# A change to a kernel

A Trainium2 kernel in Tile for eight cores. Each change is traced through the code before it is run; then its result is given, and at the end why.

## The inputs

From the reference program:

~~~python
D_MODEL = 1024
BATCH = 1
SEQ = 1024
DEPTH = 1
MEM_LEN = 256
LN_EPS = 1e-5
DN_ALPHA = (2.0 * DEPTH) ** 0.25
DN_BETA = (8.0 * DEPTH) ** -0.25
DIL_GROUPS = ((128, 1), (512, 4), (2048, 16))
N_DIL_GROUPS = 3
DIL_HEADS = 4
DIL_HEAD_DIM = 128
DIL_WIDTH = DIL_HEADS * DIL_HEAD_DIM
DIL_GROUP_COLS = N_DIL_GROUPS * DIL_HEADS * DIL_HEAD_DIM
DIL_QKV_COLS = 3 * DIL_GROUP_COLS
DIL_BLOCK = 128
REL_BUCKETS = 32
REL_MAX_DIST = 2048
HG_HEADS = 4
HG_DK = 128
HG_DV = 128
HG_WIDTH = HG_HEADS * HG_DV
HG_COLS = 4 * HG_WIDTH
HG_I_OFF = DIL_QKV_COLS + HG_WIDTH
HG_CHUNK = 64
MEM_HEADS = 4
MEM_HEAD_DIM = 128
MEM_WIDTH = MEM_HEADS * MEM_HEAD_DIM
N_BRANCHES = 3
GATE_COLS = N_BRANCHES * D_MODEL
IN_COLS = DIL_QKV_COLS + HG_COLS + MEM_WIDTH + GATE_COLS
IN_SPLITS = (DIL_QKV_COLS, DIL_QKV_COLS + HG_COLS, DIL_QKV_COLS + HG_COLS + MEM_WIDTH)
PEER_HEADS = 8
PEER_N_KEYS = 128
PEER_N_EXPERTS = PEER_N_KEYS * PEER_N_KEYS
PEER_DHALF = 128
PEER_DKEY = 2 * PEER_DHALF
def setup_float32(seed: int = 0) -> dict:
    key = jax.random.key(0)
    ks = jax.random.split(key, 18)
    f32 = jnp.float32
    def nrm(k, shape, scale):
        return jax.random.normal(k, shape, f32) * scale
    col_scale = np.ones((IN_COLS,), np.float32)
    col_scale[2 * DIL_GROUP_COLS:3 * DIL_GROUP_COLS] = DN_BETA
    col_scale[HG_I_OFF:HG_I_OFF + HG_WIDTH] = DN_BETA
    mem_scale = np.concatenate([np.ones((MEM_WIDTH,)), np.full((MEM_WIDTH,), DN_BETA)]).astype(np.float32)
    d_inv = D_MODEL ** -0.5
    return {
        'x': nrm(ks[0], (BATCH, SEQ, D_MODEL), 1.0),
        'mem': nrm(ks[1], (BATCH, MEM_LEN, D_MODEL), 1.0),
        'w_in': nrm(ks[2], (DEPTH, D_MODEL, IN_COLS), d_inv) * jnp.asarray(col_scale),
        'b_gate': nrm(ks[3], (DEPTH, GATE_COLS), 0.1),
        'w_mem_kv': nrm(ks[4], (DEPTH, D_MODEL, 2 * MEM_WIDTH), d_inv) * jnp.asarray(mem_scale),
        'rel_bias': nrm(ks[5], (REL_BUCKETS, N_DIL_GROUPS * DIL_HEADS), 0.3),
        'hgrn_lb': nrm(ks[6], (DEPTH + 1, HG_HEADS * HG_DK), 0.1),
        'hgrn_norm_w': 1.0 + nrm(ks[7], (DEPTH, HG_WIDTH), 0.05),
        'w_branch': nrm(ks[8], (DEPTH, N_BRANCHES, DIL_WIDTH, D_MODEL), DIL_WIDTH ** -0.5 * DN_BETA),
        'w_out': nrm(ks[9], (DEPTH, D_MODEL, D_MODEL), d_inv * DN_BETA),
        'ln1_g': 1.0 + nrm(ks[10], (DEPTH, D_MODEL), 0.05),
        'ln1_b': nrm(ks[11], (DEPTH, D_MODEL), 0.02),
        'w_peer_q': nrm(ks[12], (DEPTH, D_MODEL, PEER_HEADS * PEER_DKEY), d_inv),
        'peer_sub_keys': nrm(ks[13], (DEPTH, PEER_HEADS, 2, PEER_N_KEYS, PEER_DHALF), PEER_DHALF ** -0.5),
        'peer_u': nrm(ks[14], (DEPTH, PEER_N_EXPERTS, D_MODEL), d_inv),
        'peer_v': nrm(ks[15], (DEPTH, PEER_N_EXPERTS, D_MODEL), DN_BETA),
        'ln2_g': 1.0 + nrm(ks[16], (DEPTH, D_MODEL), 0.05),
        'ln2_b': nrm(ks[17], (DEPTH, D_MODEL), 0.02),
    }
def setup_float32(seed=0):
    import zlib
    import numpy as np
    out = dict(_drawn_inputs(seed))
    spreads = {}
    factors = {'b_gate': 3.343, 'rel_bias': 3.58, 'hgrn_norm_w': 3.003, 'ln2_b': 2.881}
    for name, (base, spread) in spreads.items():
        noise = np.random.default_rng([zlib.crc32(name.encode()), seed]).standard_normal(out[name].shape)
        drawn = base * np.exp(spread * noise) if base else spread * noise
        out[name] = __import__('jax').numpy.asarray(drawn.astype(out[name].dtype))
    for name, factor in factors.items():
        out[name] = (out[name] * factor).astype(out[name].dtype)
    return out
def setup_inputs():
    return {k: jnp.asarray(v).astype(jnp.bfloat16) for k, v in setup_float32(0).items()}
~~~

## The kernel

This version passes the check below. Parts that the changes do not touch are left out, as marked.

~~~python
import math
from contextlib import ExitStack
import numpy as np
import ml_dtypes
# ... lines 5 to 10 stand in the diff
F32 = mybir.dt.float32
I32 = mybir.dt.int32
X = mybir.AxisListType.X
ds = bass.ds
ALL = [list(range(8))]
ALPHA = 2.0 ** 0.25
EPS = 1e-5
NEG = -1e30
SCALE = 128 ** -0.5
# ... lines 20 to 41 left out
def _consts():
    p = np.arange(128)
    ident = np.eye(128)
    flip = np.eye(128)[::-1]
    hmask = (p[:, None] // 64 == p[None, :] // 64) & (p[None, :] >= p[:, None])
    iota = np.broadcast_to(p[None, :], (128, 128))
    ones = np.full((128, 128), 1.0 / 128)
    return np.concatenate([ident, flip, hmask, iota, ones], 1).astype(ml_dtypes.bfloat16)
def kernel(tc, ins, outs):
# ... lines 51 to 58 stand in the diff
    flag_d = nc.inline_tensor(np.repeat(np.array([[0.0], [1.0]], np.float32), 128, 1), name="halfflag")
    sel6_d = nc.inline_tensor(np.repeat(np.eye(6), 128, 1).astype(ml_dtypes.bfloat16), name="sel6")
    code = np.concatenate([np.arange(128), [16 * a + b for a in range(4) for b in range(16)], [16 * a + b for a in range(4, 16) for b in range(4)]])
    codes_d = nc.inline_tensor(code.astype(np.int32)[None], name="codes")
    neg_d = nc.inline_tensor(np.full((1, 3456), NEG).astype(ml_dtypes.bfloat16), name="negrow")
    wv_d = nc.dram_tensor("wvec_scratch", [2, 9 * 384], BF)
# ... lines 65 to 71 stand in the diff
        ident, flip, hmaskc, iota, ones = (cst[:, i * 128:(i + 1) * 128] for i in range(5))
        mhalf = P0.tile([128, 1], F32, name="mhalf")
        V.memset(mhalf[:], -0.5)
        epst = P0.tile([128, 1], F32, name="epst")
        V.memset(epst[:], EPS)
        codes = P0.tile([128, 240], I32, name="codes")
# ... lines 78 to 81 left out
        def layer_norm(pool, t, gi, out, r=slice(0, 128), act=False):
            st = pool.tile([128, 2, 6], F32, name="ln_st")
            mv = pool.tile([128, 2], F32, name="ln_mv")
            rs = pool.tile([128, 1], F32, name="ln_rs")
            for i in range(2):
                V.bn_stats(out=st[r, i], in_=t[r, i * 512:(i + 1) * 512])
            V.bn_aggr(out=mv[r], in_=st[r].rearrange("p a b -> p (a b)"))
            if act:
                S.activation(rs[r], mv[r, 1:2], AF.Sqrt, bias=epst[r])
                V.reciprocal(rs[r], rs[r])
            else:
                G.tensor_scalar(rs[r], mv[r, 1:2], EPS, None, op0=A.add)
                G.tensor_tensor(rs[r], rs[r], mhalf[r], op=A.pow)
            V.scalar_tensor_tensor(t[r], t[r], mv[r, 0:1], gi[r, 0], op0=A.subtract, op1=A.mult)
            V.scalar_tensor_tensor(out[r], t[r], rs[r], gi[r, 1], op0=A.mult, op1=A.add)
        def load_ln(n):
            lnp = P0.tile([128, 2, 1024], BF, name="lnp")
            for i in range(2):
                SY.dma_start(out=lnp[:, i], in_=ins[n + ("_g", "_b")[i]][0].partition_broadcast(128))
            return lnp
        val = P0.tile([128, 8, 2, 16], F32, name="val")
        PM = ExitStack()
        pm = PM.enter_context(tc.sbuf_pool(name="PM", bufs=1))
        gates = pm.tile([128, 3072], BF, name="gates", tag="gates")
        bg = pm.tile([6, 512], BF, name="bg")
        sel6 = pm.tile([6, 6, 128], BF, name="sel6")
        xtown = pm.tile([128, 8, 128], BF, name="xtown")
        R1 = pm.tile([128, 8, 384], BF, name="R1")
        P1 = ExitStack()
        p1 = P1.enter_context(tc.sbuf_pool(name="P1", bufs=1, side="right"))
        st = P1.enter_context(tc.sbuf_pool(name="ST", bufs=2, side="right"))
        PS = ExitStack()
        pp = PS.enter_context(tc.psum_pool(name="pp", bufs=2))
        pt = PS.enter_context(tc.psum_pool(name="pt", bufs=1))
# ... lines 116 to 128 stand in the diff
            return WG[g][:, :, i]
        def load_w(n):
            src, col = blocks[n][2:]
# ... lines 132 to 138 stand in the diff
        SY.dma_start(out=cst[:], in_=consts_d[:, :])
        onehot = p1.tile([33, 9 * 384], BF, name="onehot", tag="S1")
        relc = p1.tile([33, 3], BF, name="relc")
        V.memset(relc[:], NEG)
        G.dma_start(out=relc[0:32, :], in_=ins["rel_bias"].rearrange("r (g h) -> r g h", h=4)[:, :, ds(head, 1)].squeeze(2))
        flag = p1.tile([128, 1], F32, name="flag")
        G.dma_start(out=flag[:], in_=flag_d[ds(j, 1), :].rearrange("o p -> p o"))
        lbt = p1.tile([128, 2], BF, name="lbt")
        G.dma_start(out=lbt[:], in_=ins["hgrn_lb"][:, ds(head * 128, 128)].rearrange("l p -> p l"))
        nw = p1.tile([128, 1], BF, name="nw")
        G.dma_start(out=nw[:], in_=ins["hgrn_norm_w"][:, ds(head * 128, 128)].rearrange("l p -> p l"))
        G.dma_start(out=wv_d[0:1, :], in_=neg_d[:, :])
        ntp = [0]
        def transpose8(dst, src, evac):
            pool, name = ((pt, "tp"), (po, "o"), (pf, "f"))[ntp[0] % 3]
            ntp[0] += 1
# ... lines 155 to 177 stand in the diff
            T.matmul(ps[:, i:i + 1], onehot[:, i * 128:(i + 1) * 128], relc[:, g:g + 1], start=True, stop=True)
        wcol = p1.tile([128, 27], BF, name="wcol")
        V.tensor_copy(wcol[:], ps[:, 0:27])
        tp = pl.tile([128, 8, 128], BF, name="tpw", tag="L")
        T.transpose(tp[0:27, 0], wcol[:], ident)
        wrow = p1.tile([27, 128], BF, name="wrow")
        V.tensor_copy(wrow[:], tp[0:27, 0])
        G.dma_start(out=wv_d[1, :].rearrange("(a c) -> a c", c=128), in_=wrow[:])
        BT = p1.tile([128, 9, 256], BF, name="BT")
        wvA = bass.AP(tensor=wv_d[:, :].tensor, offset=0, ap=[[9 * 384, 2], [1, 128], [384, 9], [1, 128]])
        wvB = bass.AP(tensor=wv_d[:, :].tensor, offset=9 * 384 + 128, ap=[[1, 128], [384, 9], [1, 128]])
        G.dma_start(out=BT[:, :, 0:128], in_=wvA[ds(j, 1)].squeeze(0))
        G.dma_start(out=BT[:, :, 128:256], in_=wvB)
        ms_tiles = []
        for a in range(2):
# ... lines 193 to 238 stand in the diff
        VM = p1.tile([128, 2, 128], BF, name="VM")
        ps = pp.tile([128, 512], F32, name="acc")
        for k in range(8):
            T.matmul(ps[:, 0:256], wb("mk")[:, k], mT[:, k], start=(k == 0), stop=(k == 7))
        V.tensor_copy(KM[:], ps[:, 0:256])
        for a in range(2):
            ps = pp.tile([128, 512], F32, name="acc")
# ... lines 246 to 252 stand in the diff
            ps = pp.tile([128, 512], F32, name="acc")
            T.matmul(ps[:], sel6[:, c], bg[:], start=True, stop=False)
            for k in range(8):
                T.matmul(ps[:], xtown[:, k], wgt[:, k], start=False, stop=(k == 7))
            S.activation(gates[:, c * 512:(c + 1) * 512], ps[:], AF.Tanh, scale=0.5)
        def filler8(dst, src, evac):
            tp = pf.tile([128, 8, 128], BF, name="f")
            for k in range(8):
                T.transpose(tp[:, k], src[:, k * 128:(k + 1) * 128], ident)
            evac(dst, tp[:])
        uT = [P0.tile([128, 8, 512], BF, name=f"uT{i}", tag=f"W{i}") for i in range(4)]
        def load_u(e):
# ... lines 265 to 281 stand in the diff
            Pm = st.tile([128, 1408], BF, name="Pm")
            V.tensor_reduce(nm[:, 0:1], LA[:], axis=X, op=A.max)
            V.tensor_reduce(nm[:, 1:2], LB[:], axis=X, op=A.max)
            V.tensor_reduce(nm[:, 2:3], LC[:, 0:128], axis=X, op=A.max)
            V.tensor_reduce(nm[:, 3:4], nm[:, 0:3], axis=X, op=A.max, negate=True)
            V.tensor_reduce(nm[:, 4:5], LC[:, 128:384], axis=X, op=A.max, negate=True)
            S.activation(Pm[:, 0:512], LA[:], AF.Exp, bias=nm[:, 3:4], accum_out=zs[:, 0:1])
            S.activation(Pm[:, 512:1024], LB[:], AF.Exp, bias=nm[:, 3:4], accum_out=zs[:, 1:2])
            S.activation(Pm[:, 1024:1152], LC[:, 0:128], AF.Exp, bias=nm[:, 3:4], accum_out=zs[:, 2:3])
            S.activation(Pm[:, 1152:1408], LC[:, 128:384], AF.Exp, bias=nm[:, 4:5], accum_out=zs[:, 4:5])
            V.tensor_reduce(zs[:, 3:4], zs[:, 0:3], axis=X, op=A.add)
            V.reciprocal(zs[:, 3:5], zs[:, 3:5])
            V.tensor_scalar(Pm[:, 0:1152], Pm[:, 0:1152], zs[:, 3:4], None, op0=A.mult)
            V.tensor_scalar(Pm[:, 1152:1408], Pm[:, 1152:1408], zs[:, 4:5], None, op0=A.mult)
            PT = st.tile([128, 11, 128], BF, name="PT", bufs=1)
            for c0, n in ((0, 8), (8, 3)):
                tp = pt.tile([128, 8, 128], BF, name="tp")
                for c in range(n):
# ... lines 300 to 370 stand in the diff
            load_u(e)
        attention(1)
        for e in range(5, 8):
# ... lines 374 to 383 stand in the diff
        qe = p1.tile([128, 512], BF, name="qe")
        ke = p1.tile([128, 512], BF, name="ke")
        qa = p1.tile([128, 512], BF, name="qa")
        kl = p1.tile([128, 512], BF, name="kl")
# ... lines 388 to 399 stand in the diff
        e4 = p1.tile([128, 8, 64], F32, name="e4", tag="ht", bufs=3)
        S.activation(e4[:], aB[:], AF.Exp)
        V.tensor_tensor(qa[:], flat(e4[:]), qn[:], op=A.mult)
# ... lines 403 to 421 stand in the diff
            T.matmul(ps[:, ks], ke[:, ks], qe[:, ks], start=True, stop=True)
        V.copy_predicated(scm[:], hm[:].unsqueeze(1).to_broadcast([128, 4, 128]), ps[:].rearrange("p (a c) -> p a c", a=4))
# ... lines 424 to 430 stand in the diff
                if n < 7:
                    new = p1.tile([128, 128], F32, name="state", bufs=3)
                    V.scalar_tensor_tensor(new[:], state[:], dec[:, n:n + 1], up[:, c * 128:(c + 1) * 128], op0=A.mult, op1=A.add)
                    state = new
        attention(3)
        for e in range(12, 16):
            load_u(e)
        for hh in range(2):
            kt_ = st.tile([128, 1024], BF, name="kst", tag="xs", bufs=4)
            SY.dma_start(out=kt_[:].rearrange("p (a d) -> p a d", a=8), in_=ins["peer_sub_keys"][0].rearrange("h p n d -> n (h p) d")[:, hh * 8:(hh + 1) * 8])
            filler8(keysT[:, hh * 8:(hh + 1) * 8], kt_, V.tensor_copy)
        oT = pp.tile([128, 512], F32, name="acc")
        for kt in range(4):
            ks = slice(kt * 128, (kt + 1) * 128)
            T.matmul(oT[:, ks], iB[:, kt], scm[:, kt], start=True, stop=False)
            for c in range(2):
                n = 2 * kt + c
                T.matmul(oT[:, n * 64:(n + 1) * 64], sbf[:, n], qa[:, n * 64:(n + 1) * 64], start=False, stop=(c == 1))
        sq = p1.tile([128, 512], BF, name="sq", tag="klA")
        S.activation(sq[:], oT[:], AF.Square)
        ps = pp.tile([128, 512], F32, name="acc")
        T.matmul(ps[:], ones, sq[:], start=True, stop=True)
        rs = p1.tile([128, 512], F32, name="rs", tag="ht", bufs=3)
        S.activation(rs[:], ps[:], AF.Ln, bias=epst[:])
        S.activation(rs[:], rs[:], AF.Exp, scale=-0.5)
        gs = p1.tile([128, 512], F32, name="gs", tag="ht", bufs=3)
# ... lines 457 to 467 stand in the diff
        wout = [chunk([128, 8, 512], ins["w_out"][0].rearrange("(k p) d -> p k d", p=128)[:, :, dh * 512:(dh + 1) * 512]) for dh in range(2)]
# ... lines 469 to 475 stand in the diff
        for dh in range(2):
            sl = slice(dh * 512, (dh + 1) * 512)
            m0, m1 = mt[:, 2 * dh], mt[:, 2 * dh + 1]
            for g in range(3):
                ps = pp.tile([128, 512], F32, name="acc")
                for h in range(4):
                    T.matmul(ps[:], R1s[:, h, g], wbr[g][:, h, sl], start=(h == 0), stop=(h == 3))
                V.scalar_tensor_tensor(m0 if g == 0 else m1, gates[:, g * 1024 + dh * 512:g * 1024 + (dh + 1) * 512], 1.0, ps[:], op0=A.add, op1=A.mult)
                if g == 1:
                    V.tensor_tensor(m0, m0, m1, op=A.add)
                if g == 2:
                    V.tensor_tensor(mg[:, sl], m0, m1, op=A.add)
            tp = pt.tile([128, 8, 128], BF, name="tp")
            for k in range(4):
                T.transpose(tp[:, k], mg[:, (dh * 4 + k) * 128:(dh * 4 + k + 1) * 128], ident)
            S.mul(mgT[:, dh * 4:dh * 4 + 4], tp[:, 0:4], 0.5)
        res = pm.tile([128, 1024], F32, name="res", tag="mt")
        lst = pm.tile([128, 2, 6], F32, name="lst")
        mv = pm.tile([128, 2], F32, name="mv")
        rs1 = pm.tile([128, 1], F32, name="rs1")
        for dh in range(2):
            sl = slice(dh * 512, (dh + 1) * 512)
            ps = pp.tile([128, 512], F32, name="acc")
            for k in range(8):
                T.matmul(ps[:], mgT[:, k], wout[dh][:, k], start=(k == 0), stop=(k == 7))
            V.scalar_tensor_tensor(res[:, sl], xown[:, sl], ALPHA, ps[:], op0=A.mult, op1=A.add)
            V.bn_stats(out=lst[:, dh], in_=res[:, sl])
        V.bn_aggr(out=mv[:], in_=lst[:].rearrange("p a b -> p (a b)"))
        G.tensor_scalar(rs1[:], mv[:, 1:2], EPS, None, op0=A.add)
        G.tensor_tensor(rs1[:], rs1[:], mhalf[:], op=A.pow)
        hbf = pm.tile([128, 1024], BF, name="hbf", tag="mg")
        halves = [slice(dh * 512, (dh + 1) * 512) for dh in range(2)]
        for sl in halves:
            V.scalar_tensor_tensor(res[:, sl], res[:, sl], mv[:, 0:1], ln1[:, 0, sl], op0=A.subtract, op1=A.mult)
        for dh, sl in enumerate(halves):
            V.scalar_tensor_tensor(hbf[:, sl], res[:, sl], rs1[:], ln1[:, 1, sl], op0=A.mult, op1=A.add)
            tp = pt.tile([128, 8, 128], BF, name="tp")
            for k in range(4):
                T.transpose(tp[:, k], hbf[:, (dh * 4 + k) * 128:(dh * 4 + k + 1) * 128], ident)
            (S.copy if dh == 0 else V.tensor_copy)(hT[:, dh * 4:dh * 4 + 4], tp[:, 0:4])
        qT = pm.tile([128, 2, 16, 128], BF, name="qT", tag="gates")
        sc = pm.tile([128, 16, 128], F32, name="sc", tag="mt")
        wqv = ins["w_peer_q"][0].rearrange("(k p) c -> p k c", p=128)
        for q4 in range(4):
            wq = chunk([128, 8, 512], wqv[:, :, q4 * 512:(q4 + 1) * 512])
            ps = pp.tile([128, 512], F32, name="acc")
# ... lines 522 to 525 left out
            S.copy(qh, ps[:])
            V.tensor_tensor(ql, ps[:], qh, op=A.subtract)
# ... lines 528 to 539 left out
        V.scalar_tensor_tensor(hres[:], res[:], rs1[:], ln1[:, 1], op0=A.mult, op1=A.add)
# ... lines 541 to 543 left out
        P2 = top.enter_context(tc.sbuf_pool(name="P2", bufs=1, reuse_waits="tile"))
        pg = top.enter_context(tc.psum_pool(name="pg", bufs=2, reuse_waits="tile"))
        pt2 = top.enter_context(tc.psum_pool(name="pt2", bufs=2, reuse_waits="tile"))
        pa = top.enter_context(tc.psum_pool(name="pa", bufs=4, reuse_waits="tile"))
# ... lines 548 to 551 left out
        with tc.collective(replica_groups=ALL, shared_outs=[hTa[:]], sems=1) as cc:
            (recv,) = cc.sems
            cc.remote_dma_broadcast_einops(hTa[:], hT[:].rearrange("p k s -> p (k s)"), remote_sem=recv, repeat="R p f -> S p R f")
            cc.wait_inc(recv, 16, acquire=[hTa[:]])
# ... lines 556 to 558 left out
        V.tensor_tensor(cand[:, :, 0:64].rearrange("p h (a b) -> p h a b", a=4),
                        val[:, :, 0, 0:4].unsqueeze(3).to_broadcast([128, 8, 4, 16]),
                        val[:, :, 1:2, :].to_broadcast([128, 8, 4, 16]), op=A.add)
        V.tensor_tensor(cand[:, :, 64:112].rearrange("p h (a b) -> p h a b", a=12),
                        val[:, :, 0, 4:16].unsqueeze(3).to_broadcast([128, 8, 12, 4]),
                        val[:, :, 1:2, 0:4].to_broadcast([128, 8, 12, 4]), op=A.add)
# ... lines 565 to 575 left out
        V.tensor_tensor(gt[:], topv[:], topv[:, :, 0:1].to_broadcast([128, 8, 16]), op=A.subtract)
# ... lines 577 to 586 left out
        for p in range(2):
# ... lines 588 to 590 left out
            V.tensor_tensor(eq[:].rearrange("p (h k) a -> p h k a", h=8), eq[:].rearrange("p (h k) a -> p h k a", h=8),
                            il[:, :, p:p + 1, :].to_broadcast([128, 8, 16, 16]), op=A.mult)
            for n in (8, 4, 2):
                V.tensor_tensor(eq[:, :, 0:n], eq[:, :, 0:n], eq[:, :, n:2 * n], op=A.add)
            V.tensor_tensor(sel[:, p], eq[:, :, 0], eq[:, :, 1], op=A.add)
# ... lines 596 to 598 left out
        def u_block(e, halves=(0, 1)):
            for th_ in halves:
                ps = pa.tile([128, 512], F32, name="u")
# ... lines 602 to 604 left out
        def g_group(i):
            pc, t8 = divmod(i, 4)
            t0 = i * 8
            oab = P2.tile([128, 2, 8, 128], BF, name="oab", tag="ob", bufs=3)
# ... lines 609 to 613 left out
            V.tensor_tensor(vw(ob), vw(ob), bc(2), op=A.mult)
            for half in range(2):
# ... lines 616 to 619 left out
                dst = Gs[:, pc].rearrange("p c (i s) -> p s (c i)", s=32)[:, s0:s0 + 4, :]
                S.copy(dst, ps[:])
            if t8 == 3:
                with tc.collective(replica_groups=ALL, shared_outs=[Gr[:, pc]], sems=1) as cc:
                    (recv,) = cc.sems
                    cc.remote_dma_broadcast_einops(Gr[:, pc], Gs[:, pc], remote_sem=recv, rearrange="R p S f -> S p R f")
                    cc.wait_inc(recv, 16, acquire=[Gr[:, pc]])
        with tc.manual_schedule(engines={mybir.EngineType.PE, mybir.EngineType.Activation}):
            for e in range(5):
                u_block(e)
            S.activation(gt[:], gt[:], AF.Exp)
            for e in range(5, 7):
                u_block(e)
            V.tensor_reduce(gz[:], gt[:], axis=X, op=A.add)
            V.reciprocal(gz[:], gz[:])
            V.tensor_tensor(sel[:, 2].rearrange("p (h k) -> p h k", h=8), gt[:], gz[:].unsqueeze(2).to_broadcast([128, 8, 16]), op=A.mult)
            tp = pt2.tile([128, 8, 128], BF, name="tp2")
            for i in range(3):
                T.transpose(tp[:, i], sel[:, i], ident)
            V.tensor_copy(selT[:], tp[:, 0:3].unsqueeze(3).to_broadcast([128, 3, 128, 2]))
# ... lines 640 to 645 left out
        for pc in range(4):
            for e in range(0, 16, 4):
                ga = GA[:, e:e + 4, pc]
                V.tensor_tensor(ga, ga, Gr[:, pc].rearrange("p r (e s) -> p e r s", s=32)[:, e:e + 4], op=A.mult)
        pv = ins["peer_v"][0].rearrange("(e p) d -> p e d", p=128)
        for i in range(4):
            if i >= 2:
                vv.append(P0.tile([128, 4, 1024], BF, name=f"vv{i}", tag=f"W{i - 2}"))
            SY.dma_start(out=vv[i][:], in_=pv[:, i * 4:(i + 1) * 4, :])
        fin = P2.tile([128, 1024], F32, name="fin", tag="fin")
        fo = P2.tile([128, 1024], BF, name="fo", tag="ff")
        fa = P2.tile([128, 8, 1024], BF, name="fa", tag="sB")
        ros = []
        def finish_piece(pc):
            rows = slice(pc * 32, (pc + 1) * 32)
            ro = ros[pc]
            tp = pt2.tile([128, 8, 128], BF, name="tp2")
            for d in range(8):
                T.transpose(tp[rows, d], ro[:, d], ident)
            V.scalar_tensor_tensor(fin[rows], hres[rows], ALPHA, tp[rows].rearrange("p d c -> p (d c)"), op0=A.mult, op1=A.add)
            layer_norm(P2, fin, ln2, fo[:], rows, act=True)
        def gather(rows):
            with tc.collective(replica_groups=ALL, shared_outs=[fa[rows]], sems=1) as cc:
# ... lines 669 to 675 stand in the diff
                ro = P2.tile([128, 8, 32], BF, name="ro", bufs=3)
                for d2 in range(4):
                    ps = pa.tile([128, 512], F32, name="u")
                    for d1 in range(2):
                        dc = slice((d2 * 2 + d1) * 128, (d2 * 2 + d1 + 1) * 128)
                        for e in range(16):
                            T.matmul(ps[:, d1 * 256:(d1 + 1) * 256], vv[e // 4][:, e % 4, dc], GA[:, e, pc].rearrange("p r s -> p (r s)"), start=(e == 0), stop=(e == 15))
                    (V.tensor_copy if d2 % 2 else S.copy)(pr[:].rearrange("p r d s -> p d r s")[:, d2 * 2:d2 * 2 + 2], ps[:].rearrange("p (d r s) -> p d r s", d=2, r=8))
                    if pc and d2 == 1:
                        finish_piece(pc - 1)
                mesh.tile_mesh_einops_device(tc, ro[:].rearrange("p d s -> p (d s)"), pr[:].rearrange("p r d s -> p r (d s)"), reduce="R p S f -> S p f", op=A.add, replica_groups=ALL)
                ros.append(ro)
# ... lines 688 to 691 left out
~~~

## The check

Each version is built for the chip and then run in the instruction-level simulator with its race detector on. The run must end, and the outputs must be finite and agree with the reference within bounds. A version can fail by a data race, a semaphore race, a deadlock, NaN or inf, wrong values, a read of memory that it has not written, or a refusal by the build. The simulator fills memory that was never written with NaN and refuses most reads of bytes that still belong to an earlier tile. Tile gives a tile its slot at its first write; tiles of one tag take their slots in the order in which the code first writes them, while other ready work may be reordered; a deadlock over slots is found when the kernel is built. The race detector takes semaphore waits and drains, with what follows from them, as order. Queue order serves between TensorE's matmuls and transposes, except in the row-tile case below; on another engine it does not order a compute instruction's write after an earlier compute instruction's read, whatever the distance. It also counts as data races, when nothing orders them, two engines on one PSUM bank and 32-partition quadrant, reads included; two matmuls from different row tiles of one tiling mode into one bank and quadrant; and two Pool instructions in which different Q7 cores both read or both write the same 16 partitions, the cores being counted from each operand's start partition. A wait on an engine's compute instruction covers its earlier compute instructions. Most reads of SBUF or PSUM bytes last written under another tensor's name are refused, padding included.

## Change 1, to the kernel above

~~~diff
--- before.py
+++ after.py
@@ -5,6 +5,9 @@
 import concourse.bass as bass
 from concourse import mybir
 from concourse.kernels.custom_comms import mesh
+from concourse.kernels.custom_comms.operand import DstId, remote_transfer
+from concourse.kernels.custom_comms.subchip_allgather import plan as pair_plan
+from concourse.libnrt import TRN2_NUM_CORES_PER_NODE, PhysicalAddress
 A = mybir.AluOpType
 AF = mybir.ActivationFunctionType
 BF = mybir.dt.bfloat16
@@ -51,8 +54,8 @@
     nc = tc.nc
     V, S, G, T, SY = nc.vector, nc.scalar, nc.gpsimd, nc.tensor, nc.sync
     pid = nc.partition_id()
-    j = pid // 4
-    b_own = pid % 4
+    j = pid % 2
+    b_own = pid // 2
     head = b_own
     onehot_d = nc.inline_tensor(_bias_onehot(), name="bias_onehot")
     consts_d = nc.inline_tensor(_consts(), name="consts")
@@ -65,7 +68,7 @@
     w_in = ins["w_in"][0]
     xv = ins["x"][0].rearrange("(H s b) d -> H b s d", H=2, b=4)
     xn = ins["x"][0].rearrange("(H a p) d -> H a p d", H=2, p=128)
-    out_v = outs[0][0].rearrange("(j s b) d -> s j b d", j=2, b=4)
+    out_v = outs[0][0].rearrange("(j s b) d -> s b j d", j=2, b=4)
     with ExitStack() as top:
         P0 = top.enter_context(tc.sbuf_pool(name="P0", bufs=1))
         cst = P0.tile([128, 640], BF, name="cst")
@@ -116,13 +119,13 @@
         pl = PS.enter_context(tc.psum_pool(name="pl", bufs=3))
         po = PS.enter_context(tc.psum_pool(name="po", bufs=1))
         pf = PS.enter_context(tc.psum_pool(name="pf", bufs=1))
-        XT = [pm.tile([128, 8, 512], BF, name=f"XT{i}", tag=f"C{3 + i}") for i in range(2)]
+        XT = pm.tile([128, 8, 512], BF, name="XT", tag="C3")
         WG = [P0.tile([128, 8, 4, 128], BF, name=f"W{i}", tag=f"W{i}") for i in range(4)]
         wv = w_in.rearrange("(k p) c -> p k c", p=128)
         wm = ins["w_mem_kv"][0].rearrange("(k p) c -> p k c", p=128)
-        blocks = {"k0": (0, 0, wv, 1536), "q0": (0, 1, wv, 0), "k1": (0, 2, wv, 2048), "k2": (0, 3, wv, 2560),
+        blocks = {"f": (0, 0, wv, 4608), "k0": (0, 1, wv, 1536), "k1": (0, 2, wv, 2048), "k2": (0, 3, wv, 2560),
                   "v0": (1, 0, wv, 3072), "v1": (1, 1, wv, 3584), "v2": (1, 2, wv, 4096), "hi": (1, 3, wv, 5120),
-                  "q1": (2, 0, wv, 512), "q2": (2, 1, wv, 1024), "f": (2, 2, wv, 4608), "hq": (2, 3, wv, 5632),
+                  "q0": (2, 0, wv, 0), "q1": (2, 1, wv, 512), "q2": (2, 2, wv, 1024), "hq": (2, 3, wv, 5632),
                   "g": (3, 0, wv, 6144), "mq": (3, 1, wv, 6656), "mk": (3, 2, wm, 0), "mv": (3, 3, wm, 512)}
         def wb(n):
             g, i = blocks[n][:2]
@@ -132,7 +135,7 @@
             SY.dma_start(out=wb(n), in_=src[:, :, ds(head * 128 + col, 128)])
         n_chunk = [0]
         def chunk(shape, src):
-            t = pm.tile(shape, BF, name="chunk", tag=f"C{n_chunk[0] % 5}")
+            t = pm.tile(shape, BF, name="chunk", tag=f"C{(0, 1, 2, 4, 3)[n_chunk[0] % 5]}")
             n_chunk[0] += 1
             SY.dma_start(out=t[:], in_=src)
             return t
@@ -155,23 +158,18 @@
             tp = pool.tile([128, 8, 128], BF, name=name)
             for k in range(8):
                 T.transpose(tp[:, k], src[:, k * 128:(k + 1) * 128], ident)
-            evac(dst, tp[:])
-        xs_tiles = {}
-        for slot in range(2):
-            for b in range(4):
-                xs = st.tile([128, 1024], BF, name="xs", bufs=4)
-                sl = j if slot == 0 else 1 - j
-                SY.dma_start(out=xs[:], in_=xn[ds(sl, 1), b].squeeze(0))
-                xs_tiles[slot, b] = xs
-                if slot == 0 and b == 3:
-                    load_w("k0")
-                    SY.dma_start(out=onehot[:], in_=onehot_d[:, :])
-                    for i in ("q0", "k1"):
-                        load_w(i)
-                transpose8(XT[slot][:, :, b * 128:(b + 1) * 128], xs, V.tensor_copy if b % 2 == 0 else S.copy)
-        for i in ("q1", "k2", "q2", "v0", "v1", "v2"):
+            return evac(dst, tp[:])
+        for b in range(4):
+            xs = st.tile([128, 1024], BF, name="xs", bufs=4)
+            SY.dma_start(out=xs[:], in_=xn[ds(j, 1), b].squeeze(0))
+            if b == 3:
+                load_w("f")
+                load_w("hi")
+                SY.dma_start(out=onehot[:], in_=onehot_d[:, :])
+            first = transpose8(XT[:, :, b * 128:(b + 1) * 128], xs, V.tensor_copy if b % 2 == 0 else S.copy)
+        for i in ("k0", "k1", "k2", "v0", "v1", "v2", "q0", "q1", "q2"):
             load_w(i)
-        V.tensor_copy(xtown[:], XT[0][:].rearrange("p k (s b) -> p k s b", b=4)[:, :, :, ds(b_own, 1)].squeeze(3))
+        V.tensor_copy(xtown[:], XT[:].rearrange("p k (s b) -> p k s b", b=4)[:, :, :, ds(b_own, 1)].squeeze(3))
         ps = pl.tile([128, 512], F32, name="L")
         for i in range(27):
             g = 0 if i < 21 else i // 3 - 6
@@ -193,46 +191,103 @@
             ms = st.tile([128, 1024], BF, name="ms", tag="xs", bufs=4)
             SY.dma_start(out=ms[:], in_=ins["mem"][0, a * 128:(a + 1) * 128, :])
             ms_tiles.append(ms)
-        for i in ("mk", "mv", "mq", "f", "hq", "hi", "g"):
+        for i in ("mk", "mv", "mq", "hq", "g"):
             load_w(i)
         SY.dma_start(out=bg[:], in_=ins["b_gate"][0].rearrange("(a c) -> a c", a=6))
         SY.dma_start(out=sel6[:], in_=sel6_d[:, :].rearrange("a (b c) -> a b c", b=6))
-        def proj_d(n, slot, evac, c0=0):
+        hA1 = p1.tile([128, 4], F32, name="hA1")
+        dl = p1.tile([128, 1], F32, name="dl")
+        G.tensor_tensor(dl[:], lbt[:, 0:1], lbt[:, 1:2], op=A.subtract)
+        with tc.issue_after(first.ins if hasattr(first, 'ins') else first):
+            S.activation(dl[:], dl[:], AF.Tanh, scale=0.5)
+        G.tensor_scalar(hA1[:, 0:1], dl[:], 0.25, 0.75, op0=A.mult, op1=A.add)
+        G.tensor_scalar(hA1[:, 1:2], dl[:], -0.25, 0.25, op0=A.mult, op1=A.add)
+        G.tensor_scalar(hA1[:, 2:3], hA1[:, 0:1], -1.0, 1.0, op0=A.mult, op1=A.add)
+        G.tensor_scalar(hA1[:, 3:4], hA1[:, 1:2], -1.0, None, op0=A.mult)
+        nwh = p1.tile([128, 1], F32, name="nwh")
+        G.tensor_scalar(nwh[:], nw[:], 0.5, None, op0=A.mult)
+        rmask = p1.tile([128, 2, 512], BF, name="rmask")
+        G.memset(rmask[:], 1.0)
+        G.memset(rmask[:, 0].rearrange("p (n c) -> p n c", c=64)[:, :, 0:1], 0.0)
+        iB = p1.tile([128, 4, 128], BF, name="iB")
+        ihz = p1.tile([128, 4, 2, 128], BF, name="ihz")
+        G.memset(ihz[:], 0.0)
+        scm = p1.tile([128, 4, 128], BF, name="scm")
+        G.memset(scm[:], 0.0)
+        hm = p1.tile([128, 128], mybir.dt.uint16, name="hm")
+        V.tensor_copy(hm[:], hmaskc)
+        def proj_d(n, evac):
             ps = pp.tile([128, 512], F32, name="acc")
             for k in range(8):
-                T.matmul(ps[:, 0:512 - c0], wb(n)[:, k], XT[slot][:, k, c0:512], start=(k == 0), stop=(k == 7))
-            evac(ps[:, 0:512 - c0])
+                T.matmul(ps[:], wb(n)[:, k], XT[:, k], start=(k == 0), stop=(k == 7))
+            evac(ps[:])
+        PK = p1.tile([128, 2560], BF, name="PK")
+        PA = p1.tile([128, 2560], BF, name="PA")
+        kk = lambda t: t[:, 0:1024].rearrange("p (g s) -> p g s", g=2)
+        vk = lambda t: t[:, 1152:2176].rearrange("p (b g c) -> p b g c", b=4, g=2)
+        sk = lambda t: (t[:, 2304:2432], t[:, 2432:2560])
         QT = p1.tile([128, 4, 512], BF, name="QT")
         K0B = p1.tile([128, 512], BF, name="K0B")
-        K0A = p1.tile([128, 128], BF, name="K0A")
-        K12 = p1.tile([128, 2, 2, 512], BF, name="K12")
-        first = []
-        proj_d("k0", 0, lambda p: first.append(S.copy(K0B[:], p)))
-        proj_d("q0", 0, lambda p: S.mul(QT[:, 0], p, SCALE))
-        proj_d("k1", 0, lambda p: V.tensor_copy(K12[:, 0, 1], p))
-        proj_d("k0", 1, lambda p: S.copy(K0A[:], p), c0=384)
-        proj_d("k1", 1, lambda p: V.tensor_copy(K12[:, 0, 0], p))
-        proj_d("q1", 0, lambda p: S.mul(QT[:, 1], p, SCALE))
-        proj_d("k2", 0, lambda p: V.tensor_copy(K12[:, 1, 1], p))
-        proj_d("k2", 1, lambda p: V.tensor_copy(K12[:, 1, 0], p))
-        proj_d("q2", 0, lambda p: S.mul(QT[:, 2], p, SCALE))
-        VB = p1.tile([128, 4, 3, 128], BF, name="VB")
-        VA = p1.tile([128, 4, 2, 128], BF, name="VA")
-        V0A = p1.tile([128, 128], BF, name="V0A")
+        VB = p1.tile([128, 4, 128], BF, name="VB")
+        th = p1.tile([128, 512], F32, name="th")
+        key = p1.tile([128, 512], F32, name="key")
+        aB = p1.tile([128, 8, 64], F32, name="aB")
+        aF = p1.tile([128, 512], F32, name="aF")
+        ekF = p1.tile([128, 512], F32, name="ekF", tag="ht", bufs=3)
+        klF = p1.tile([128, 512], BF, name="klF", tag="klA")
+        proj_d("f", lambda p: S.activation(th[:], p, AF.Tanh, scale=0.5))
+        V.tensor_scalar(key[:], th[:], hA1[:, 3:4], hA1[:, 2:3], op0=A.mult, op1=A.add)
+        S.activation(th[:], th[:], AF.Ln, scale=hA1[:, 1:2], bias=hA1[:, 0:1])
+        V.tensor_tensor_scan(aF[:], rmask[:, 1], th[:], 0.0, op0=A.mult, op1=A.add)
+        S.activation(ekF[:], aF[:], AF.Exp, scale=-1.0, bias=aF[:, 511:512])
+        V.tensor_tensor(klF[:], ekF[:], key[:], op=A.mult)
+        ps = pp.tile([128, 512], F32, name="acc")
+        for kt in range(4):
+            for k in range(8):
+                T.matmul(ps[:, kt * 128:(kt + 1) * 128], XT[:, k, 128 * kt:128 * kt + 128], WG[1][:, k, 3, :], start=(k == 0), stop=(k == 7))
+        pi = ps[:].rearrange("p (a c) -> p a c", a=4)
+        S.copy(iB[:], pi)
+        V.tensor_copy(ihz[0:64, :, 0], pi[0:64])
+        V.tensor_copy(ihz[64:128, :, 1], pi[64:128])
+        proj_d("k0", lambda p: S.copy(K0B[:], p))
+        G.tensor_copy(PK[:, 1024:1152], K0B[:, 384:512])
+        for g in (1, 2):
+            proj_d(f"k{g}", lambda p: V.tensor_copy(kk(PK)[:, g - 1], p))
         for b in range(4):
             ps = pp.tile([128, 512], F32, name="acc")
             for k in range(8):
-                T.matmul(ps[:, 0:384], XT[0][:, k, b::4], WG[1][:, k, 0:3, :], start=(k == 0), stop=(k == 7))
-            V.tensor_copy(VB[:, b].rearrange("p a c -> p (a c)"), ps[:, 0:384])
-            ps = pp.tile([128, 512], F32, name="acc")
-            for k in range(8):
-                T.matmul(ps[:, 0:256], XT[1][:, k, b::4], WG[1][:, k, 1:3, :], start=(k == 0), stop=(k == 7))
-            S.copy(VA[:, b].rearrange("p a c -> p (a c)"), ps[:, 0:256])
+                T.matmul(ps[:, 0:384], XT[:, k, b::4], WG[1][:, k, 0:3, :], start=(k == 0), stop=(k == 7))
+            S.copy(VB[:, b], ps[:, 0:128])
+            V.tensor_copy(vk(PK)[:, b], ps[:, 128:384].rearrange("p (g c) -> p g c", g=2))
         ps = pp.tile([128, 512], F32, name="acc")
         for k in range(8):
-            T.matmul(ps[:, 0:128], XT[1][:, k, 384:512], WG[1][:, k, 0, :], start=(k == 0), stop=(k == 7))
-        S.copy(V0A[:], ps[:, 0:128])
-        mT = p1.tile([128, 8, 256], BF, name="mT", tag="key")
+            T.matmul(ps[:, 0:128], XT[:, k, 384:512], WG[1][:, k, 0, :], start=(k == 0), stop=(k == 7))
+        S.copy(PK[:, 2176:2304], ps[:, 0:128])
+        tp = pt.tile([128, 8, 128], BF, name="tp")
+        for kt in range(4):
+            T.transpose(tp[:, kt], klF[:, kt * 128:(kt + 1) * 128], ident)
+        klFT = p1.tile([128, 4, 128], BF, name="klFT")
+        V.tensor_copy(klFT[:], tp[:, 0:4])
+        ps = pp.tile([128, 512], F32, name="acc")
+        for kt in range(4):
+            T.matmul(ps[:, 0:128], klFT[:, kt], iB[:, kt], start=(kt == 0), stop=(kt == 3))
+        V.tensor_copy(sk(PK)[0], ps[:, 0:128])
+        V.tensor_tensor(sk(PK)[1], ps[:, 0:128], sk(PK)[0], op=A.subtract)
+        node = TRN2_NUM_CORES_PER_NODE
+        with (tc.collective(replica_groups=ALL, shared_outs=[PA[:]], sems=2) as cc,
+              tc.spectator_scope("pair_exchange", notify=False)):
+            arrived, passed = cc.sems
+            sig = cc.remote_sem_update_broadcast(passed).ins
+            for arm in tc.SwitchCoreId([mybir.EngineType.Pool], n=node if pair_plan(2, 0) == pair_plan(2, 1) else 4 * node):
+                (w,) = [w for w in pair_plan(2, arm.node_id_4 & 1)[arm.pa.phys].writes if w.dst != arm.pa.phys]
+                pa_ = PhysicalAddress.from_phys(w.dst)
+                cc.remote_dma_fused([remote_transfer(dst_ids=[DstId(rid=pa_.rid, pnc=pa_.pnc)], dma_engine_mask=w.engines,
+                                                     remote_sem=arrived.sem, src=PK[:], dst=PA[:])])
+            cc.wait_inc(arrived, 8, acquire=[PA[:]])
+            cc.wait_inc(passed, sig.remote_sem_inc(), acquire=[PA[:]])
+        for g in range(3):
+            proj_d(f"q{g}", lambda p: S.mul(QT[:, g], p, SCALE))
+        mT = p1.tile([128, 8, 256], BF, name="mT")
         for a in range(2):
             transpose8(mT[:, :, a * 128:(a + 1) * 128], ms_tiles[a], V.tensor_copy)
         KM = p1.tile([128, 256], BF, name="KM")
@@ -246,7 +301,7 @@
             for k in range(8):
                 T.matmul(ps[:, 0:128], mT[:, k, a * 128:(a + 1) * 128], wb("mv")[:, k], start=(k == 0), stop=(k == 7))
             V.tensor_copy(VM[:, a], ps[:, 0:128])
-        proj_d("mq", 0, lambda p: S.mul(QT[:, 3], p, SCALE))
+        proj_d("mq", lambda p: S.mul(QT[:, 3], p, SCALE))
         wg = w_in.rearrange("(k p) c -> p k c", p=128)
         def gate(c):
             wgt = chunk([128, 8, 512], wg[:, :, 7168 + c * 512:7168 + (c + 1) * 512])
@@ -265,17 +320,18 @@
             us = st.tile([128, 1024], BF, name="us", tag="xs", bufs=4)
             SY.dma_start(out=us[:], in_=ins["peer_u"][0, e * 128:(e + 1) * 128, :])
             filler8(uT[e // 4][:, :, (e % 4) * 128:(e % 4 + 1) * 128], us, V.tensor_copy if e % 2 else S.copy)
-        S1 = p1.tile([128, 2, 4, 3, 128], BF, name="S1", tag="S1")
+        S1 = p1.tile([128, 4, 2, 3, 128], BF, name="S1", tag="S1")
         def attention(b):
             LA, LB, LC = (pl.tile([128, 512], F32, name="L") for _ in range(3))
             bs = slice(b, 512, 4)
             T.matmul(LA[:], flip, BT[:, 3 - b:7 - b, 128:256], start=True, stop=False)
             T.matmul(LA[:], QT[:, 0, bs], K0B[:].rearrange("p (s b) -> p b s", b=4), start=False, stop=True)
             T.matmul(LB[:], flip, BT[:, 7:9, :], start=True, stop=False)
-            T.matmul(LB[:, 0:256], QT[:, 1, bs], K12[:, 0, :, bs], start=False, stop=False)
-            T.matmul(LB[:, 256:512], QT[:, 2, bs], K12[:, 1, :, bs], start=False, stop=True)
+            for g in range(2):
+                for i, kt in enumerate((PA, PK)):
+                    T.matmul(LB[:, g * 256 + i * 128:g * 256 + (i + 1) * 128], QT[:, 1 + g, bs], kk(kt)[:, g, bs], start=False, stop=(g + i == 2))
             T.matmul(LC[:, 0:128], flip, BT[:, 3 - b:7 - b, 96:128].rearrange("p v s -> p s v"), start=True, stop=False)
-            T.matmul(LC[:, 0:128], QT[:, 0, bs], K0A[:], start=False, stop=True)
+            T.matmul(LC[:, 0:128], QT[:, 0, bs], PA[:, 1024:1152], start=False, stop=True)
             T.matmul(LC[:, 128:384], QT[:, 3, bs], KM[:], start=True, stop=True)
             nm = st.tile([128, 5], F32, name="nm")
             zs = st.tile([128, 5], F32, name="zs")
@@ -300,71 +356,26 @@
                     T.transpose(tp[:, c], Pm[:, (c0 + c) * 128:(c0 + c + 1) * 128], ident)
                 V.tensor_copy(PT[:, c0:c0 + n], tp[:, 0:n])
             o = po.tile([128, 512], F32, name="o")
-            vs = [VB[:, i, 0] for i in range(4)] + [VA[:, b, 0], VB[:, b, 1], VA[:, b, 1], VB[:, b, 2], V0A[:]]
+            vs = [VB[:, i] for i in range(4)] + [vk(PA)[:, b, 0], vk(PK)[:, b, 0], vk(PA)[:, b, 1], vk(PK)[:, b, 1], PA[:, 2176:2304]]
             for i, vt in enumerate(vs):
                 T.matmul(o[:, 0:128], vt, PT[:, i], start=(i == 0), stop=(i == 8))
             for i in range(2):
                 T.matmul(o[:, 128:256], VM[:, i], PT[:, 9 + i], start=(i == 0), stop=(i == 1))
-            S.copy(S1[:, 0, b, 0:3:2, :], o[:, 0:256].rearrange("p (a c) -> p a c", a=2))
-        hA1 = p1.tile([128, 4], F32, name="hA1")
-        dl = p1.tile([128, 1], F32, name="dl")
-        G.tensor_tensor(dl[:], lbt[:, 0:1], lbt[:, 1:2], op=A.subtract)
-        with tc.issue_after(first[0].ins if hasattr(first[0], 'ins') else first[0]):
-            S.activation(dl[:], dl[:], AF.Tanh, scale=0.5)
-        G.tensor_scalar(hA1[:, 0:1], dl[:], 0.25, 0.75, op0=A.mult, op1=A.add)
-        G.tensor_scalar(hA1[:, 1:2], dl[:], -0.25, 0.25, op0=A.mult, op1=A.add)
-        G.tensor_scalar(hA1[:, 2:3], hA1[:, 0:1], -1.0, 1.0, op0=A.mult, op1=A.add)
-        G.tensor_scalar(hA1[:, 3:4], hA1[:, 1:2], -1.0, None, op0=A.mult)
-        nwh = p1.tile([128, 1], F32, name="nwh")
-        G.tensor_scalar(nwh[:], nw[:], 0.5, None, op0=A.mult)
-        rmask = p1.tile([128, 2, 512], BF, name="rmask")
-        G.memset(rmask[:], 1.0)
-        G.memset(rmask[:, 0].rearrange("p (n c) -> p n c", c=64)[:, :, 0:1], 0.0)
-        iA = p1.tile([128, 4, 128], BF, name="iA")
-        iB = p1.tile([128, 4, 128], BF, name="iB")
-        ihz = p1.tile([128, 4, 2, 128], BF, name="ihz")
-        G.memset(ihz[:], 0.0)
-        scm = p1.tile([128, 4, 128], BF, name="scm")
-        G.memset(scm[:], 0.0)
-        hm = p1.tile([128, 128], mybir.dt.uint16, name="hm")
-        V.tensor_copy(hm[:], hmaskc)
-        th = p1.tile([128, 2, 512], F32, name="th")
-        key = p1.tile([128, 2, 512], F32, name="key", tag="key")
-        lf = th
-        for slot in (1, 0):
-            proj_d("f", slot, lambda p: S.activation(th[:, slot], p, AF.Tanh, scale=0.5))
-        V.tensor_scalar(key[:], th[:], hA1[:, 3:4], hA1[:, 2:3], op0=A.mult, op1=A.add)
-        S.activation(lf[:], th[:], AF.Ln, scale=hA1[:, 1:2], bias=hA1[:, 0:1])
-        aB = p1.tile([128, 8, 64], F32, name="aB")
-        aA = p1.tile([128, 512], F32, name="aA")
-        V.tensor_tensor_scan(aA[:], rmask[:, 1], lf[:, 1], 0.0, op0=A.mult, op1=A.add)
-        V.tensor_tensor_scan(aB[:].rearrange("p n c -> p (n c)"), rmask[:, 0], lf[:, 0], 0.0, op0=A.mult, op1=A.add)
+            S.copy(S1[:, b, 0, 0:3:2, :], o[:, 0:256].rearrange("p (a c) -> p a c", a=2))
         def flat(t):
             return t.rearrange("p n c -> p (n c)")
         for e in range(2):
             load_u(e)
         attention(0)
+        V.tensor_tensor_scan(flat(aB[:]), rmask[:, 0], th[:], 0.0, op0=A.mult, op1=A.add)
         qn = p1.tile([128, 512], BF, name="qn")
         gn = p1.tile([128, 512], BF, name="gn")
         tg = p1.tile([128, 512], BF, name="tg")
-        proj_d("hq", 0, lambda p: S.copy(qn[:], p))
-        for slot in (1, 0):
-            ps = pp.tile([128, 512], F32, name="acc")
-            for kt in range(4):
-                for k in range(8):
-                    lhs = XT[slot][:, k, 128 * kt:128 * kt + 128]
-                    T.matmul(ps[:, kt * 128:(kt + 1) * 128], lhs, WG[1][:, k, 3, :], start=(k == 0), stop=(k == 7))
-            pv_ = ps[:].rearrange("p (a c) -> p a c", a=4)
-            if slot == 1:
-                S.copy(iA[:], pv_)
-            else:
-                S.copy(iB[:], pv_)
-                V.tensor_copy(ihz[0:64, :, 0], pv_[0:64])
-                V.tensor_copy(ihz[64:128, :, 1], pv_[64:128])
+        proj_d("hq", lambda p: S.copy(qn[:], p))
         def evac_g(p):
             S.activation(tg[:], p, AF.Tanh, scale=0.5)
             V.tensor_copy(gn[:], p)
-        proj_d("g", 0, evac_g)
+        proj_d("g", evac_g)
         for c in range(3):
             gate(c)
         for e in range(2, 5):
@@ -374,10 +385,6 @@
             load_u(e)
         for c in range(3, 6):
             gate(c)
-        ekA = p1.tile([128, 512], F32, name="ekA", tag="ht", bufs=3)
-        klA = p1.tile([128, 512], BF, name="klA", tag="klA")
-        S.activation(ekA[:], aA[:], AF.Exp, scale=-1.0, bias=aA[:, 511:512])
-        V.tensor_tensor(klA[:], ekA[:], key[:, 1], op=A.mult)
         df = p1.tile([128, 8, 64], F32, name="df", tag="ht", bufs=3)
         e1 = p1.tile([128, 8, 64], F32, name="e1", tag="ht", bufs=3)
         e2 = p1.tile([128, 8, 64], F32, name="e2", tag="ht", bufs=3)
@@ -388,12 +395,12 @@
         dec = p1.tile([128, 8], F32, name="dec")
         V.tensor_tensor(df[:], aB[:, :, 63:64].to_broadcast([128, 8, 64]), aB[:], op=A.subtract)
         S.activation(e1[:], df[:], AF.Exp)
-        V.tensor_tensor(kl[:], flat(e1[:]), key[:, 0], op=A.mult)
+        V.tensor_tensor(kl[:], flat(e1[:]), key[:], op=A.mult)
         S.activation(dec[:], aB[:, :, 63:64].squeeze(2), AF.Exp)
         df2 = p1.tile([128, 8, 64], F32, name="df2", tag="ht", bufs=3)
         V.tensor_tensor(df2[:], aB[:], aB[:, :, 31:32].to_broadcast([128, 8, 64]), op=A.subtract)
         S.activation(e2[:], df2[:], AF.Exp, scale=-1.0)
-        V.tensor_tensor(ke[:], flat(e2[:]), key[:, 0], op=A.mult)
+        V.tensor_tensor(ke[:], flat(e2[:]), key[:], op=A.mult)
         e3 = p1.tile([128, 8, 64], F32, name="e3", tag="ht", bufs=3)
         S.activation(e3[:], df2[:], AF.Exp)
         V.tensor_tensor(qe[:], flat(e3[:]), qn[:], op=A.mult)
@@ -403,19 +410,15 @@
         attention(2)
         for e in range(8, 12):
             load_u(e)
-        klT = p1.tile([128, 8, 128], BF, name="klT")
+        klT = p1.tile([128, 4, 128], BF, name="klT")
         tp = pt.tile([128, 8, 128], BF, name="tp")
         for kt in range(4):
-            T.transpose(tp[:, kt], klA[:, kt * 128:(kt + 1) * 128], ident)
-        for kt in range(4):
-            T.transpose(tp[:, 4 + kt], kl[:, kt * 128:(kt + 1) * 128], ident)
-        V.tensor_copy(klT[:], tp[:])
+            T.transpose(tp[:, kt], kl[:, kt * 128:(kt + 1) * 128], ident)
+        V.tensor_copy(klT[:], tp[:, 0:4])
         sbf = p1.tile([128, 8, 128], BF, name="sbf")
         state = p1.tile([128, 128], F32, name="state", bufs=3)
-        ps = pp.tile([128, 512], F32, name="acc")
-        for kt in range(4):
-            T.matmul(ps[:, 0:128], klT[:, kt], iA[:, kt], start=(kt == 0), stop=(kt == 3))
-        V.tensor_scalar(state[:], ps[:, 0:128], flag[:], None, op0=A.mult)
+        V.tensor_tensor(state[:], sk(PA)[0], sk(PA)[1], op=A.add)
+        V.tensor_scalar(state[:], state[:], flag[:], None, op0=A.mult)
         ps = pp.tile([128, 512], F32, name="acc")
         for kt in range(4):
             ks = slice(kt * 128, (kt + 1) * 128)
@@ -424,7 +427,7 @@
         for hh in range(2):
             up = pp.tile([128, 512], F32, name="acc")
             for i in range(2):
-                T.matmul(up[:, i * 256:(i + 1) * 256], klT[:, 4 + 2 * hh + i], ihz[:, 2 * hh + i], start=True, stop=True)
+                T.matmul(up[:, i * 256:(i + 1) * 256], klT[:, 2 * hh + i], ihz[:, 2 * hh + i], start=True, stop=True)
             for c in range(4):
                 n = 4 * hh + c
                 S.copy(sbf[:, n], state[:])
@@ -457,11 +460,11 @@
         V.scalar_tensor_tensor(gs[:], tg[:], 1.0, gn[:], op0=A.add, op1=A.mult)
         V.scalar_tensor_tensor(gs[:], gs[:], nwh[:], oT[:], op0=A.mult, op1=A.mult)
         for dst in range(2):
-            V.tensor_tensor(S1[:, dst, :, 1, :].rearrange("p b s -> p s b"), gs[:].rearrange("p (s b) -> p s b", b=4), rs[:].rearrange("p (s b) -> p s b", b=4), op=A.mult)
-        G.tensor_copy(S1[:, 1, :, 0:3:2, :], S1[:, 0, :, 0:3:2, :])
+            V.tensor_tensor(S1[:, :, dst, 1, :].rearrange("p b s -> p s b"), gs[:].rearrange("p (s b) -> p s b", b=4), rs[:].rearrange("p (s b) -> p s b", b=4), op=A.mult)
+        G.tensor_copy(S1[:, :, 1, 0:3:2, :], S1[:, :, 0, 0:3:2, :])
         with tc.collective(replica_groups=ALL, shared_outs=[R1[:]], sems=1) as cc:
             (recv,) = cc.sems
-            cc.remote_dma_broadcast_einops(R1[:], S1[:].rearrange("p h b g s -> p (h b) (g s)"), remote_sem=recv, rearrange="R p S f -> S p R f")
+            cc.remote_dma_broadcast_einops(R1[:], S1[:].rearrange("p b h g s -> p (b h) (g s)"), remote_sem=recv, rearrange="R p S f -> S p R f")
             cc.wait_inc(recv, 16, acquire=[R1[:]])
         SY.dma_start(out=xown[:], in_=xv[ds(j, 1), ds(b_own, 1)].squeeze(0).squeeze(0))
         wbr = [chunk([128, 4, 1024], ins["w_branch"][0, g].rearrange("(h p) d -> p h d", p=128)) for g in range(3)]
@@ -469,7 +472,7 @@
         ln1 = load_ln("ln1")
         SY.dma_start(out=codes[:], in_=codes_d[0].partition_broadcast(128))
         R1s = pm.tile([128, 4, 3, 128], BF, name="R1s")
-        V.tensor_copy(R1s[:], R1[:, ds(j * 4, 4), :].rearrange("p h (g s) -> p h g s", g=3))
+        V.tensor_copy(R1s[:], R1[:].rearrange("p (h j) c -> p h j c", j=2)[:, :, ds(j, 1), :].squeeze(2).rearrange("p h (g s) -> p h g s", g=3))
         mg = pm.tile([128, 1024], BF, name="mg", tag="mg")
         mt = pm.tile([128, 4, 512], F32, name="mt", tag="mt")
         mgT = pm.tile([128, 8, 128], BF, name="mgT")
@@ -669,7 +672,7 @@
                 (recv,) = cc.sems
                 cc.remote_dma_broadcast_einops(fa[rows], fo[rows], remote_sem=recv, repeat="R p f -> S p R f")
                 cc.wait_inc(recv, 16, acquire=[fa[rows]])
-            SY.dma_start(out=out_v[rows], in_=fa[rows].rearrange("p (j b) d -> p j b d", j=2))
+            SY.dma_start(out=out_v[rows], in_=fa[rows].rearrange("p (b j) d -> p b j d", j=2))
         with tc.manual_schedule(engines={mybir.EngineType.PE, mybir.EngineType.Activation}):
             for pc in range(4):
                 pr = P2.tile([128, 8, 8, 32], BF, name="pr", tag="ob", bufs=3)
~~~

### Trace

1. Hunks in order.
 - Imports: `DstId`, `remote_transfer`, `pair_plan`, and node constants.
 - Rank map: `j = pid % 2`, `b_own = pid // 2`. `out_v` becomes `s b j d`.
 - `XT` becomes one tile on tag C3. `blocks` is re-slotted over W0..W3, and chunk tags run 0,1,2,4,3.
 - The x loop goes from eight loads to four. `transpose8` returns its evacuation.
 - The HGRN constants and masks move up.
 - New `PK`/`PA` [128,2560] BF, a forget-gate prefix path (`aF`, `ekF`, `klF`, `klFT`), and a pair exchange with semaphores `arrived` and `passed`. `mT` leaves tag `key`.
 - `S1` becomes [128,b,h,3,128]. Attention operands come from `PA`/`PK`, the state from `sk(PA)`, and `klT` is halved.
 - R1 send and `R1s` pick are re-ordered, as is the final `fa` view.

2. Rank map. Rank 5 was (j=1,b=1); it is now (j=1,b=2). The send uses `p b h g s -> p (b h) (g s)`, so destination S = 2b+h, which is the new pid of (j=h, b). Do the receivers pick the right sources? A source with head h and half j sits at R = 2h+j. `R1[:].rearrange("p (h j) c -> p h j c", j=2)[:, :, ds(j, 1), :]` takes R = j, 2+j, 4+j, 6+j, which are heads 0..3 of the own half. For rank 5 that is 1,3,5,7. `S1` is filled as `S1[:, b, 0, 0:3:2, :]`, then `S1[:, :, dst, 1, :]`, then the copy from h=0 to h=1, so all 24 blocks are written.

3. Output. Source rank R=2b+j holds tokens j*512+4s+b. `fa[rows].rearrange("p (b j) d -> p b j d", j=2)` against `s b j d` gives b step 1024, j step 524288, s step 4096. Rank 5, s=0 lands at token 514 = 512+2, which is right. The DRAM pattern is now four dims that do not merge (before, b and d merged). The innermost run is 2 KiB and dim 0 is 32 partitions. The Trainium skill does not say how many dims a DMA may carry here, so this stays a residual risk.

4. Weight slots. The loads are f, hi; k0,k1,k2,v0,v1,v2,q0,q1,q2; mk,mv,mq,hq,g: 16 names, 16 entries, and each pair (g,i) is distinct. The columns agree with the old table. Can a uT first write block on a reader coded later? W0 (f,k0,k1,k2) is last read in `proj_d("k2")`, before `load_u(0)`. W1 (v, hi) is read before the exchange, uT1 starts at e=4. W2's last reader is `hq`, after attention(0), and uT2 starts at e=8. W3's last is `g`, and uT3 starts at e=12. No cycle.

5. Tag C3. Gate chunks n=0..5 take C0,C1,C2,C4,C3,C0. Chunk 4 needs XT released; XT's last reader is `proj_d("g", evac_g)`, written before `gate(0)`. Gates read `xtown`, a copy. Then wbr take 1,2,4, wout 3,0, wq 1,2,4,3. All are 8 KiB and the reuse goes forward. This closes on `proj_d("g", evac_g)`.

6. `first`. `return evac(dst, tp[:])`: at b=3 evac is `S.copy`, so `first` is an Activation instruction, the same engine as the tanh on `dl`. `dl` needs only `lbt`, and `first` needs nothing of `dl`, so the NoSync edge makes no cycle.

7. HGRN prefix. `th` takes tanh; `key` reads it; then Ln overwrites `th` in place, ordered by Tile's WAR tracking. `aF` is a full scan with `rmask[:, 1]` (ones). `ekF` = exp(aF_end − aF), at most about 1, then `klF`. `aB` scans the same `th` later with `rmask[:, 0]`, and nothing rewrites `th` in between. rmask, hA1, ihz, scm and hm are written above their first reads. Tag `ht` starts with ekF, then df, e1, e2 (slot of ekF), df2, e3, e4, rs, gs; ekF's only reader is klF. `klA` holds klF and then sq; klF is read by four transposes well before.

8. PSUM. pp 2 + pt 1 + pl 3 + po 1 + pf 1 = 8 banks, unchanged. In the V loop, `S.copy(VB[:, b], ps[:, 0:128])` and `V.tensor_copy(vk(PK)[:, b], ...)` read one bank from two engines, and the Trainium skill's PSUM page counts read against read as a collision. Tile serialises two engines' accesses to one bank of one tensor, so they are ordered. The `iB`/`ihz` reads close likewise. The hi groups run one after another in disjoint columns, each closed before the next `start`, so a cleared bit destroys no open sum. `klFT` fills columns 0:4 of tp and only `tp[:, 0:4]` is read. Vector instructions have at most one PSUM input: `sk(PK)[1]` takes ps and SBUF.

9. PK coverage. kk 0:1024 by g=1,2; 1024:1152 by Pool from K0B (both SBUF); vk 1152:2176 by b=0..3, 256 each; 2176:2304 by `S.copy`; sk 2304:2432 and 2432:2560. The 2560 columns are all written before the DMA reads `PK[:]`. Program position puts all writers before the collective, so the dependency is traced.

10. PA reads. Old K0A was k0 of the other half, columns 384:512, now `PA[:, 1024:1152]`. V0A is likewise 2176:2304. VA becomes `vk(PA)[:, b, g]`, with b outermost as written. In LB, PA goes to columns 0:128 and 256:384, PK to 128:256 and 384:512, matching BT's earlier-then-own halves. `stop=(g + i == 2)` is true only at g=1,i=1. On j=0, PA holds the later half; BT's first half comes from row 0 of wv_d, filled with NEG, so those scores vanish.

11. State. The sender's full-half decayed sum is exactly what the old code formed from klA and iA. It travels as hi + residual in bf16, so precision is close to fp32. `state = hi + lo`, times `flag` (0 for j=0, finite contents, so no NaN). `klT[:, 2*hh+i]` spans 0..3 of 4.

12. Exchange. Who writes PA? Each arm keeps the one write with `w.dst != arm.pa.phys` and sends PK into the peer's PA; the unpack `(w,) =` fails at build if there is not exactly one. Does the peer match logical pid^1? The chip groups 2k and 2k+1 in an SEngine, and plan length 2 suggests that pair, but the plan body is not printed. `wait_inc(arrived, 8)` must equal engines times increment; `w.engines` is also not printed. The 16 used elsewhere is for a broadcast from eight ranks, so 8 is not directly contradicted by it.

13. Is the semaphore order sound? `arrived` is met by one sender only, once per kernel. `passed` is updated by broadcast and waited to `sig.remote_sem_inc()`, the builder's own count. Two separate semaphores, so neither wait can be filled by the other's increments. With `notify=False`, the effect on ready signals lies in unprinted builder code. PA has no earlier local writer or reader, so a peer's early write disturbs no tile content visible here. PA reads in attention come after `acquire=[PA[:]]` on both waits. No PK rewrite follows the send.

14. Space in P1 and related tags. Out: K0A 256, K12 4096, VB 3072, VA 2048, V0A 256, iA 1024, th 4096, key 4096, aA 2048, klT 2048 = 23040. In: PK and PA 10240, VB 1024, th 2048, key 2048, mT 4096, aF 2048, klFT 1024, klT 1024 = 23552. The growth is 512 bytes; the total cannot be formed.

15. Weighing. The layout, slots, masks and state algebra close. No fault follows from printed lines. The riskiest new access is the remote write into PA with its count of 8, ordered before attention by `cc.wait_inc(arrived, 8, acquire=[PA[:]])`. What remains is the builder's handling of that exchange (hang or semaphore race) and the four-dim output DMA (refusal). The forecast is a pass with moderate confidence.

Verdict before the run: it passes the check (chance of passing: 66 in 100).

### Result

The version passed the check.

## Why change 1 passed

A near version produced NaN or inf:

~~~text
concourse.bass_interp.WorkerFailure: Worker process crashed during simulation: 1 (exit code 1), 2 (exit code 1), 3 (exit code 1), 4 (exit code 1), 5 (exit code 1), 6 (exit code 1), 7 (exit code 1), 8 (exit code 1)
Worker 1 raised bass_rust.NonfiniteError: PK_291 has 69 nan elements, 0.02105712890625%
(The other workers' errors are in this exception's `raised`, and on stderr.)
~~~

From that version to this one:

~~~diff
--- before.py
+++ after.py
@@ -226,5 +226,5 @@
         kk = lambda t: t[:, 0:1024].rearrange("p (g s) -> p g s", g=2)
         vk = lambda t: t[:, 1152:2176].rearrange("p (b g c) -> p b g c", b=4, g=2)
-        sk = lambda t: t[:, 2304:2560].bitcast(F32)
+        sk = lambda t: (t[:, 2304:2432], t[:, 2432:2560])
         QT = p1.tile([128, 4, 512], BF, name="QT")
         K0B = p1.tile([128, 512], BF, name="K0B")
@@ -272,5 +272,6 @@
         for kt in range(4):
             T.matmul(ps[:, 0:128], klFT[:, kt], iB[:, kt], start=(kt == 0), stop=(kt == 3))
-        V.tensor_copy(sk(PK), ps[:, 0:128])
+        V.tensor_copy(sk(PK)[0], ps[:, 0:128])
+        V.tensor_tensor(sk(PK)[1], ps[:, 0:128], sk(PK)[0], op=A.subtract)
         node = TRN2_NUM_CORES_PER_NODE
         with (tc.collective(replica_groups=ALL, shared_outs=[PA[:]], sems=2) as cc,
@@ -417,5 +418,6 @@
         sbf = p1.tile([128, 8, 128], BF, name="sbf")
         state = p1.tile([128, 128], F32, name="state", bufs=3)
-        V.tensor_scalar(state[:], sk(PA), flag[:], None, op0=A.mult)
+        V.tensor_tensor(state[:], sk(PA)[0], sk(PA)[1], op=A.add)
+        V.tensor_scalar(state[:], state[:], flag[:], None, op0=A.mult)
         ps = pp.tile([128, 512], F32, name="acc")
         for kt in range(4):
~~~

The easiest place to break is the carried state, the one fp32 quantity sent inside the bf16 tile `PK`. The passing code writes `V.tensor_copy(sk(PK)[0], ps[:, 0:128])` and then the residual by `A.subtract`, so every one of the 2560 columns holds a real bf16 number. The receiver adds `sk(PA)[0]` and `sk(PA)[1]` into the fp32 `state`.

The near version kept the same 256 columns as `t[:, 2304:2560].bitcast(F32)`. Its 128 x 128 fp32 values leave 16384 low halves that, read as bf16, are arbitrary bit patterns. About one in 256 has an all-ones exponent, so roughly 64 NaN were to be expected. The message reports 69 in `PK_291`, and 69 of 128 x 2560 = 327680 is its 0.02105712890625%. The values were sound; the check judged them by the tile's dtype, likely when the remote transfer read `src=PK[:]`. That rule comes from the message. A copy that keeps the dtype moves the bytes unchanged, so the bitcast would likely be harmless on a chip (not run).

The exchange itself holds because `cc.wait_inc(arrived, 8, acquire=[PA[:]])`, which executes nothing and holds no engine by itself, makes this core's later reads of `PA`, those of attention and `state`, wait for the count, and nothing rewrites `PK` after the send.

The trace in hindsight. The forecast was right. Steps 9 to 13 decided it, but step 11 took the hi/residual split for a precision measure and missed the finiteness check it satisfies.

Step 3, "four dims that do not merge": in DRAM, s (step 4096, count 32) and b (step 1024, count 4) do merge into one dim of 128 at step 1024.

Step 7, "e1, e2 (slot of ekF), df2": `df2` is written before `e2`, so `df2` is the fourth first write and takes the slot of `ekF`; `e2` is fifth.

Step 8, "`klFT` fills columns 0:4 of tp": transposes of `klF` fill them, and `klFT` is copied from them.

Step 11, "precision is close to fp32": two bf16 parts carry about 16 significand bits against 24.

The pass settles step 3's four-dim DMA, and for the simulator step 12's pairing and count of 8. Steps 12 and 13 rested on unprinted `pair_plan` and builder code.

To carry over. When a change packs fp32 data into a bf16 tile that a remote transfer sends as bf16, as `src=PK[:]` does here, check that each element is finite as bf16, because this check then counts NaN by that dtype; a bf16 value plus its bf16 residual passes where a bitcast did not.
